# A change to a kernel

A Trainium2 kernel in Tile. Each change is traced through the code before it is run; then its result is given, and at the end why.

## The inputs

From the reference program:

~~~python
D_MODEL = 2048
BATCH = 1
SEQ = 512
DEPTH = 1
CHUNK = 64
Q_BLOCK = 128
SB_HEAD_DIM = 64
SB_WIDTH = D_MODEL // 2
SB_HEADS = SB_WIDTH // SB_HEAD_DIM
CONV_GROUP_DIM = 64
CONV_WIDTH = D_MODEL // 4
CONV_GROUPS = CONV_WIDTH // CONV_GROUP_DIM
CONV_KERNEL = 31
SG_HEAD_DIM = 128
SG_WIDTH = D_MODEL // 4
SG_HEADS = SG_WIDTH // SG_HEAD_DIM
SG_CHUNK = 128
D_MIX = SB_WIDTH + CONV_WIDTH + SG_WIDTH
D_IN_PROJ = 3 * SB_WIDTH + 2 * CONV_WIDTH + 2 * SG_WIDTH
D_FF = ((8 * D_MODEL // 3 + 255) // 256) * 256
FFN_CONV_KERNEL = 3
EPS = 1e-6
kernel_name = 'hybrid_sb_conformer_sgmlp_block'
_first_inputs = setup_inputs
_narrow_inputs = setup_inputs
~~~

The reference program's inputs, by name, type and shape:

~~~text
x: float32 [1, 512, 2048]
mix_norm: float32 [1, 2048]
w_in: float32 [1, 2048, 5120]
conv_w: float32 [1, 31, 512]
conv_b: float32 [1, 512]
conv_ln_g: float32 [1, 512]
conv_ln_b: float32 [1, 512]
sg_v_norm: float32 [1, 512]
sg_w: float32 [1, 4, 128, 128]
sg_b: float32 [1, 4, 128]
merge_norm: float32 [1, 2048]
w_out: float32 [1, 2048, 2048]
ffn_norm: float32 [1, 2048]
w_gate: float32 [1, 2048, 5632]
w_up: float32 [1, 2048, 5632]
ffn_conv_w: float32 [1, 3, 5632]
ffn_conv_b: float32 [1, 5632]
w_down: float32 [1, 5632, 2048]
final_norm: float32 [2048]
~~~

## The kernel

This version passes the check below.

~~~python
import math
from contextlib import ExitStack
import concourse.bass as bass
import concourse.tile as tile
from concourse import mybir
from concourse.masks import make_identity
from concourse._compat import with_exitstack
F32 = mybir.dt.float32
F32R = mybir.dt.float32r
AF = mybir.ActivationFunctionType
ALU = mybir.AluOpType
P = 128
S = 512
D = 2048
KT = D // P
NT = S // P
DFF = 5632
NF = DFF // P
SBW = 1024
O_K, O_V, O_CV, O_SG = 1024, 2048, 3072, 4096
CVW = 512
SGW = 512
TAPS = 31
EPS = 1e-6
SLACK = 1.0
GELU_C = math.sqrt(2.0 / math.pi)
class Issue:
    RATE = {"scalar": (0.2, 0.00083), "vector": (0.12, 0.00104), "gpsimd": (0.15, 0.0012)}
    OPS = {
        ("vector", "tensor_copy"): 0.00052, ("vector", "reciprocal"): 0.0064,
        ("gpsimd", "tensor_tensor"): 0.0024, ("scalar", "copy"): 0.00083,
    }
    def __init__(self, tc):
        nc = tc.nc
        self.tc = tc
        self.now = self.clock = 0.0
        self.free = {"scalar": 0.0, "vector": 0.0, "gpsimd": 0.0}
        self.tasks = []
        self.seq = 0
        self.scalar = _Engine(self, nc.scalar, "scalar")
        self.vector = _Engine(self, nc.vector, "vector")
        self.gpsimd = _Engine(self, nc.gpsimd, "gpsimd")
    def spawn(self, gen, delay=0.0):
        self.seq += 1
        self.tasks.append([self.now + delay, self.seq, gen])
    def _step(self, t):
        self.now = t[0]
        try:
            d = next(t[2])
            t[0] = self.now + max(d, 0.05)
        except StopIteration:
            self.tasks.remove(t)
        self.now = self.clock
    def pe(self, us):
        self.clock += us
        self.now = self.now + us
    def tick(self):
        self.now = self.clock
        while self.tasks:
            t = min(self.tasks, key=lambda t: (t[0], t[1]))
            if t[0] > self.clock:
                return
            self._step(t)
    def need(self, cond):
        while not cond():
            t = min(self.tasks, key=lambda t: (t[0], t[1]))
            self.clock = max(self.clock, t[0])
            self._step(t)
class _Engine:
    def __init__(self, issue, eng, name):
        self.issue, self.eng, self.name = issue, eng, name
    def __getattr__(self, op):
        f = getattr(self.eng, op)
        def call(*a, **k):
            out = k["out"] if "out" in k else a[0]
            n = 1
            for d in out.shape[1:]:
                n *= d
            fix, per = Issue.RATE[self.name]
            per = Issue.OPS.get((self.name, op), per)
            i = self.issue
            i.free[self.name] = max(i.free[self.name], i.now) + fix + per * n
            ins = f(*a, **k)
            if self.name == "scalar":
                i.tc.keep_in_program_order(ins)
            return i.free[self.name] - i.now + 0.1
        return call
@with_exitstack
def trunk_kernel(
    ctx: ExitStack,
    tc: tile.TileContext,
    x, mix_norm, w_in, conv_w, conv_b, conv_ln_g, conv_ln_b, sg_v_norm, sg_w, sg_b,
    merge_norm, w_out, ffn_norm, w_gate, w_up, ffn_conv_w, ffn_conv_b, w_down, final_norm,
    out,
):
    nc = tc.nc
    x, out = x[0], out[0]
    w_in, w_out, w_gate, w_up, w_down = w_in[0], w_out[0], w_gate[0], w_up[0], w_down[0]
    iss = Issue(tc)
    act_, vec, pool = iss.scalar, iss.vector, iss.gpsimd
    const = ctx.enter_context(tc.tile_pool(name="const", bufs=1))
    up_stage, mix_stage, gating_stage = ExitStack(), ExitStack(), ExitStack()
    act = up_stage.enter_context(tc.tile_pool(name="act", bufs=32))
    wp = mix_stage.enter_context(tc.tile_pool(name="wp", bufs=3))
    sb = gating_stage.enter_context(tc.tile_pool(name="sb", bufs=1))
    dram = ctx.enter_context(tc.tile_pool(name="dram", bufs=1, space=bass.MemoryType.DRAM))
    psum = ctx.enter_context(tc.tile_pool(name="psum", bufs=1, space=bass.MemoryType.PSUM))
    NS2K = 39
    def s2k(name, dt=F32):
        return sb.tile([P, S], dt, tag="s2k", bufs=NS2K, name=name)
    def mm(name):
        return psum.tile([P, S], F32, tag="mm", bufs=4, name=name)
    def zz(name):
        return psum.tile([P, S], F32, tag="zz", bufs=4, name=name)
    zfree = [4]
    def zget(name):
        while zfree[0] == 0:
            yield 0.3
        zfree[0] -= 1
        return zz(name)
    def zput():
        zfree[0] += 1
    def act_tile(name):
        return act.tile([P, S], F32R, tag="act", name=name)
    def matmul(o, lhsT, rhs, start, stop, f32=False):
        n = 1
        for d in rhs.shape[1:]:
            n *= d
        iss.pe(max(0.00042 * n * (4 if f32 else 1), 0.43 if f32 else 0.109))
        return nc.tensor.matmul(o, lhsT=lhsT, rhs=rhs, start=start, stop=stop, skip_group_check=True)
    def transpose(o, in_, identity):
        iss.pe(0.107)
        nc.tensor.transpose(out=o, in_=in_, identity=identity)
    def exp_ln_table():
        iss.free["scalar"] = max(iss.free["scalar"], iss.now) + 2.6
        tc.keep_in_program_order(nc.scalar.preload_act_table_set("natural_log_exp_and_others"))
    exp_ln_table()
    ident = const.tile([P, P], F32, name="ident")
    make_identity(nc, ident)
    rows_m = const.tile([16, P], F32, name="rows_m")
    nc.scalar.dma_start(out=rows_m, in_=mix_norm[0].rearrange("(k p) -> k p", p=P))
    def columns(rows, n, name):
        ps = zz(f"ps_{name}")
        transpose(ps[:, 0:n], rows, ident[0:n, 0:n])
        t = const.tile([P, n], F32, name=name)
        vec.tensor_copy(t, ps[:, 0:n])
        return t
    cols_m = columns(rows_m, 16, "cols_m")
    def gcol(i):
        return cols_m[:, i : i + 1] if i < 16 else cols_a[:, i - 16 : i - 15]
    ones_f = const.tile([P, P], F32, name="ones_f")
    pool.memset(ones_f, 1.0)
    neghalf = const.tile([P, 1], F32, name="neghalf")
    pool.memset(neghalf, -0.5)
    eps_t = const.tile([P, 1], F32, name="eps_t")
    pool.memset(eps_t, EPS)
    def wcols(src, c0, n=KT):
        return [(src, 4 * q, 4, c0, 256) for q in range(n // 4)]
    SB_KT = list(range(8))
    OUT_ORDER = list(range(8, 12)) + SB_KT + list(range(12, 16))
    plan = []
    for half in range(2):
        plan += wcols(w_in, O_CV + 256 * half) + wcols(w_in, O_CV + CVW + 256 * half)
    for g in range(4):
        for o in (O_V, 0, O_K):
            plan += wcols(w_in, o + 256 * g)
    for i in (2, 3, 0, 1):
        plan += wcols(w_in, O_SG + 256 * i)
    for nb in range(4):
        plan += [(w_out, OUT_ORDER[2 * i], 2, nb * S, S) for i in range(KT // 2)]
    NG = NF // 4
    last_plan = len(plan)
    raws, halves = {}, {}
    wpos = [0]
    def w_load(i):
        if i < len(plan):
            src, k0, nk, c0, ncol = plan[i]
            raws[i] = wp.tile([P, nk, ncol], F32, tag="raw", bufs=3, name="w_raw")
            nc.sync.dma_start(
                out=raws[i],
                in_=src[k0 * P : (k0 + nk) * P, c0 : c0 + ncol].rearrange("(k p) c -> p k c", p=P),
            )
    def split(hi, lo, src, hi_eng=None, lo_eng=None):
        if hi_eng is None:
            act_.copy(hi, src)
        else:
            hi_eng.tensor_copy(hi, src)
        return (lo_eng or vec).tensor_tensor(out=lo, in0=src, in1=hi.bitcast(F32), op=ALU.subtract)
    def w_split(j):
        i, s = divmod(j, 2)
        if i >= len(plan):
            return
        nk, ncol = plan[i][2] // 2, plan[i][4]
        hi = wp.tile([P, nk, ncol], F32R, tag="whi", bufs=4, name="w_hi")
        lo = wp.tile([P, nk, ncol], F32R, tag="wlo", bufs=4, name="w_lo")
        iss.now -= 1.5
        split(hi, lo, raws[i][:, s * nk : (s + 1) * nk, :])
        iss.now += 1.5
        halves[j] = (hi, lo)
        if s == 1:
            del raws[i]
            w_load(i + 3)
    def w_next():
        j = wpos[0]
        wpos[0] += 1
        return halves.pop(j)
    def w_ahead():
        if wpos[0] + 2 < 2 * last_plan:
            w_split(wpos[0] + 2)
    def mm3(o, lh, ll, rh, rl, first, last):
        matmul(o, lh, rh, first, False)
        matmul(o, lh, rl, False, False)
        return matmul(o, ll, rh, False, last)
    def proj_t(h, hook=None):
        banks = [mm("pt") for _ in range(2)]
        for kt in range(KT):
            kk = kt % 2
            if kk == 0:
                hi, lo = w_next()
            for m in range(2):
                cs = slice(m * P, (m + 1) * P)
                mm3(banks[m], hi[:, kk, cs], lo[:, kk, cs], h[kt][0], h[kt][1], kt == 0, kt == KT - 1)
                if m == 0:
                    iss.tick()
            if kk == 0:
                w_ahead()
            if hook:
                hook(kt)
            iss.tick()
        return banks
    def proj_n(h):
        banks = [mm("pn") for _ in range(2)]
        for kt in range(KT):
            kk = kt % 2
            if kk == 0:
                hi, lo = w_next()
            for tt in range(NT):
                ts_ = slice(tt * P, (tt + 1) * P)
                half = (tt % 2) * 256
                mm3(
                    banks[tt // 2][:, half : half + 256],
                    h[kt][0][:, ts_], h[kt][1][:, ts_], hi[:, kk, :], lo[:, kk, :],
                    kt == 0 and tt % 2 == 0, kt == KT - 1,
                )
                if tt == 1:
                    iss.tick()
            if kk == 0:
                w_ahead()
            iss.tick()
        return banks
    def rows_by_weight(banks, lhs, first, last, tick=True):
        hi, lo = w_next()
        for tt in range(NT):
            ts_ = slice(tt * P, (tt + 1) * P)
            end = mm3(banks[tt], lhs[0][:, ts_], lhs[1][:, ts_], hi[:, 0, :], lo[:, 0, :], first, last)
            if tt == 1:
                w_ahead()
                iss.tick()
        iss.tick()
        return end
    def rstd_cols(out_, in_, n):
        pool.tensor_scalar(out=out_, in0=in_, scalar1=1.0 / n, scalar2=EPS, op0=ALU.mult, op1=ALU.add)
        return pool.tensor_tensor(out=out_, in0=out_, in1=neghalf.to_broadcast(list(out_.shape)), op=ALU.pow)
    def rstd_wide(out_, ms):
        act_.activation(out_, ms, AF.Ln, bias=eps_t)
        yield act_.activation(out_, out_, AF.Exp, scale=-0.5)
        t = s2k("newton")
        yield pool.tensor_tensor(out=t, in0=out_, in1=out_, op=ALU.mult)
        w = vec.scalar_tensor_tensor(out=t, in0=ms, scalar=EPS, in1=t, op0=ALU.add, op1=ALU.mult)
        yield w
        zput()
        pool.tensor_scalar(out=t, in0=t, scalar1=-0.5, scalar2=1.5, op0=ALU.mult, op1=ALU.add)
        yield pool.tensor_tensor(out=out_, in0=out_, in1=t, op=ALU.mult)
    def pool_copy(out_, in_):
        return pool.tensor_scalar(out=out_, in0=in_, scalar1=1.0, scalar2=0.0, op0=ALU.mult, op1=ALU.add)
    def token_stats(name, junk_tile):
        ssq = const.tile([P, NT, 4], F32, name=f"ssq_{name}")
        rs = const.tile([P, NT], F32, name=f"rstd_{name}")
        def add(tt, b, src):
            act_.activation(junk_tile(), src, AF.Square, accum_out=ssq[:, tt, b : b + 1])
            return ssq[:, tt, b : b + 1]
        def finish_(tt):
            acc = ssq[:, tt, :]
            pool.tensor_tensor(out=acc[:, 0:2], in0=acc[:, 0:2], in1=acc[:, 2:4], op=ALU.add)
            pool.tensor_tensor(out=acc[:, 0:1], in0=acc[:, 0:1], in1=acc[:, 1:2], op=ALU.add)
            rstd_cols(rs[:, tt : tt + 1], acc[:, 0:1], D)
        return rs, add, finish_
    def token_row(rs, name):
        ps = zz("ps_row")
        for tt in range(NT):
            dg = const.tile([P, P], F32, tag="diag", bufs=2, name="diag")
            pool.tensor_scalar(
                out=dg, in0=ident, scalar1=rs[:, tt : tt + 1], scalar2=0.0, op0=ALU.mult, op1=ALU.add
            )
            matmul(ps[:, tt * P : (tt + 1) * P], ones_f, dg, True, True, f32=True)
        r = const.tile([P, S], F32, name=f"row_{name}")
        vec.tensor_copy(r, ps)
        return r
    def load_transposed(parts_, b, tag_fn, g0):
        res = []
        for c in range(4):
            ps = tag_fn("ps_tr")
            for tt in range(NT):
                transpose(ps[:, tt * P : (tt + 1) * P], parts_[tt][:, c * P : (c + 1) * P], ident)
            hi, lo = act_tile("hT_hi"), act_tile("hT_lo")
            g = gcol(g0 + 4 * b + c)
            act_.activation(hi, ps, AF.Copy, scale=g)
            vec.scalar_tensor_tensor(
                out=lo, in0=ps, scalar=g, in1=hi.bitcast(F32), op0=ALU.mult, op1=ALU.subtract
            )
            res.append((hi, lo))
        return res
    xblk = []
    for b in range(4):
        xblk.append([s2k(f"x_{b}_{tt}") for tt in range(NT)])
        for tt in range(NT):
            nc.sync.dma_start(out=xblk[b][tt], in_=x[tt * P : (tt + 1) * P, b * S : (b + 1) * S])
        if b < 3:
            w_load(b)
    rows_a = const.tile([48, P], F32, name="rows_a")
    for i, v in enumerate((merge_norm, ffn_norm)):
        nc.sync.dma_start(out=rows_a[16 * i : 16 * i + 16, :], in_=v[0].rearrange("(k p) -> k p", p=P))
    for i, v in enumerate((conv_b, conv_ln_g, conv_ln_b, sg_v_norm)):
        nc.sync.dma_start(out=rows_a[32 + 4 * i : 36 + 4 * i, :], in_=v[0].rearrange("(k p) -> k p", p=P))
    rows_c = const.tile([TAPS * 4, P], F32, name="rows_c")
    nc.sync.dma_start(out=rows_c, in_=conv_w[0].rearrange("k (c p) -> (k c) p", p=P))
    rows_f = [const.tile([2 * NF, P], F32, name=f"rows_f{i}") for i in range(2)]
    nc.sync.dma_start(out=rows_f[0], in_=ffn_conv_w[0, 0:2].rearrange("k (c p) -> (k c) p", p=P))
    nc.sync.dma_start(out=rows_f[1][0:NF, :], in_=ffn_conv_w[0, 2].rearrange("(c p) -> c p", p=P))
    nc.sync.dma_start(out=rows_f[1][NF : 2 * NF, :], in_=ffn_conv_b[0].rearrange("(c p) -> c p", p=P))
    sgb = const.tile([P, SGW], F32, name="sgb")
    nc.sync.dma_start(out=sgb, in_=sg_b[0].rearrange("h i -> (h i)").partition_broadcast(P))
    hT = load_transposed(xblk[0], 0, zz, 0)
    for j in range(3):
        w_split(j)
    def next_x(kt):
        if kt % 4 == 1 and kt < 12:
            hT.extend(load_transposed(xblk[kt // 4 + 1], kt // 4 + 1, zz, 0))
    cols_a, cols_c, cols_f = None, None, None
    def gains(kt):
        nonlocal cols_a, cols_c, cols_f
        if kt == 0:
            cols_a = columns(rows_a, 48, "cols_a")
            cols_c = columns(rows_c, TAPS * 4, "cols_c")
            cols_f = [columns(rows_f[i], 2 * NF, f"cols_f{i}") for i in range(2)]
    ones128 = const.tile([P, P], F32R, name="ones128")
    pool.tensor_scalar(out=ones128, in0=ones_f, scalar1=1.0 / 128, scalar2=0.0, op0=ALU.mult, op1=ALU.add)
    o64 = s2k("o64")[:, 0:P]
    pool.memset(o64, 0.0)
    pool.memset(o64[0:64, 0:64], 1.0 / 64)
    pool.memset(o64[64:128, 64:128], 1.0 / 64)
    ones64 = const.tile([P, P], F32R, name="ones64")
    pool_copy(ones64, o64)
    tri_f = s2k("tri_f")[:, 0:P]
    pool.memset(tri_f, -1.0)
    nc.gpsimd.affine_select(
        out=tri_f, in_=tri_f, pattern=[[-1, P]], base=0, channel_multiplier=1,
        compare_op=ALU.is_ge, fill=0.0,
    )
    tri = const.tile([P, P], F32R, name="tri")
    pool_copy(tri, tri_f)
    mask_f = s2k("mask_f")[:, 0 : 3 * P]
    pool.memset(mask_f, 0.0)
    nc.gpsimd.affine_select(
        out=mask_f[:, 0 : 2 * P].rearrange("p (n c) -> p n c", n=2),
        in_=mask_f[:, 0 : 2 * P].rearrange("p (n c) -> p n c", n=2),
        pattern=[[0, 2], [1, P]], base=0, channel_multiplier=-1, compare_op=ALU.is_gt, fill=-1e30,
    )
    mask = const.tile([P, 3 * P], F32R, name="mask")
    pool_copy(mask, mask_f)
    ident_r = const.tile([P, P], F32R, name="ident_r")
    pool_copy(ident_r, ident)
    negones = const.tile([P, P], F32R, name="negones")
    pool.tensor_scalar(out=negones, in0=ones_f, scalar1=-1.0, scalar2=0.0, op0=ALU.mult, op1=ALU.add)
    rstd1, add1, fin1 = token_stats("x", lambda: s2k("junk"))
    row1 = [None]
    def stats_x():
        for tt in range(NT):
            for b in range(4):
                add1(tt, b, xblk[b][tt])
                yield 0.7
            fin1(tt)
        yield 2.0
        row1[0] = token_row(rstd1, "x")
    iss.spawn(stats_x())
    Yn = [None] * KT
    def col_sum(o, ones, t):
        hi, lo = s2k("cs_hi", F32R), s2k("cs_lo", F32R)
        yield split(hi, lo, t, hi_eng=vec) + SLACK
        matmul(o, ones, hi, True, False)
        matmul(o, ones, lo, False, True)
        yield 0.2
    def finish(kt, Y, ones):
        sq = s2k("sq")
        yield act_.activation(sq, Y, AF.Square)
        ss = yield from zget("ss")
        yield from col_sum(ss, ones, sq)
        yield from rstd_wide(sq, ss)
        yn = s2k("Yn")
        yield vec.scalar_tensor_tensor(
            out=yn, in0=Y, scalar=gcol(16 + kt), in1=sq, op0=ALU.mult, op1=ALU.mult
        )
        Yn[kt] = yn
    def conv_tile(ct, h):
        acc = s2k("cv_acc")
        def tap(k):
            return cols_c[:, 4 * k + ct : 4 * k + ct + 1]
        yield vec.tensor_scalar(
            out=acc, in0=h, scalar1=tap(TAPS - 1), scalar2=gcol(48 + ct), op0=ALU.mult, op1=ALU.add
        )
        for k in range(TAPS - 2, -1, -1):
            sh = TAPS - 1 - k
            yield vec.scalar_tensor_tensor(
                out=acc[:, sh:S], in0=h[:, 0 : S - sh], scalar=tap(k), in1=acc[:, sh:S], op0=ALU.mult, op1=ALU.add
            )
        return acc
    def conv_norm(acc):
        mu = yield from zget("mu")
        yield from col_sum(mu, ones64, acc)
        w = vec.tensor_tensor(out=acc, in0=acc, in1=mu, op=ALU.subtract)
        yield w
        zput()
        sq = s2k("cv_sq")
        yield act_.activation(sq, acc, AF.Square)
        var = yield from zget("var")
        yield from col_sum(var, ones64, sq)
        yield from rstd_wide(sq, var)
        yield pool.tensor_tensor(out=acc, in0=acc, in1=sq, op=ALU.mult)
    conv_in, conv_out = [], []
    def conv_worker():
        for ct in range(4):
            while len(conv_in) <= ct:
                yield 1.0
            acc = yield from conv_tile(ct, conv_in[ct])
            yield from conv_norm(acc)
            conv_out.append(acc)
        for ct in range(4):
            w = act_.activation(
                conv_out[ct], conv_out[ct], AF.Silu, bias=gcol(56 + ct), scale=gcol(52 + ct)
            )
        exp_ln_table()
        yield w
        for ct in range(4):
            yield from finish(8 + ct, conv_out[ct], ones64)
    def glu(a, s):
        for m in range(2):
            w = act_.activation(s[m], s[m], AF.Sigmoid)
        exp_ln_table()
        yield w
        for m in range(2):
            yield pool.tensor_tensor(out=a[m], in0=a[m], in1=s[m], op=ALU.mult)
            conv_in.append(a[m])
    iss.spawn(conv_worker())
    def by_row(banks, name):
        res = [s2k(name) for _ in banks]
        for m, t in enumerate(res):
            w = vec.tensor_tensor(out=t, in0=banks[m], in1=row1[0], op=ALU.mult)
        return res, w
    for half in range(2):
        banks = proj_t(hT, next_x if half == 0 else None)
        if half == 0:
            gains(0)
            iss.need(lambda: row1[0] is not None)
        a_sb, _ = by_row(banks, "cv_a")
        g_sb, w = by_row(proj_t(hT), "cv_g")
        iss.spawn(glu(a_sb, g_sb), w)
    def evac_v(banks):
        tiles = []
        for tt in range(NT):
            vf = sb.tile([P, 256], F32, tag="vf", bufs=2, name="vf")
            src = banks[tt // 2][:, (tt % 2) * 256 : (tt % 2) * 256 + 256]
            act_.activation(vf, src, AF.Copy, scale=rstd1[:, tt : tt + 1])
            v = sb.tile([P, 4, 2, 64], F32R, tag="v", bufs=8, name="v")
            vfr = vf.rearrange("p (h d) -> p h d", h=4)
            act_.copy(v[:, :, 0, :], vfr)
            vec.tensor_tensor(out=v[:, :, 1, :], in0=vfr, in1=v[:, :, 0, :].bitcast(F32), op=ALU.subtract)
            tiles.append(v)
        return tiles
    HALF = [(slice(0, 64), slice(64, 128)), (slice(64, 128), slice(0, 64))]
    heads_in = []
    def stack_q(f, i):
        a, b = HALF[i]
        qt = s2k("qt", F32R)
        yield act_.copy(qt[a, :], f[a, :])
        yield vec.tensor_tensor(out=qt[b, :], in0=f[a, :], in1=qt[a, :].bitcast(F32), op=ALU.subtract)
        return qt
    def stack_k(f, i):
        a, b = HALF[i]
        k1, k2 = s2k("k1", F32R), s2k("k2", F32R)
        yield act_.copy(k1[a, :], f[a, :])
        pool_copy(k1[b, :], k1[a, :].bitcast(F32))
        yield vec.tensor_tensor(out=k2[a, :], in0=f[a, :], in1=k1[a, :].bitcast(F32), op=ALU.subtract)
        yield pool_copy(k2[b, :], k2[a, :].bitcast(F32)) + SLACK
        return k1, k2
    def stack_group(qf, kf, v):
        for hl in range(4):
            q = yield from stack_q(qf[hl // 2], hl % 2)
            k = yield from stack_k(kf[hl // 2], hl % 2)
            heads_in.append((q, k, v))
            while len(heads_in) > started[0] + 1:
                yield 1.0
    started, merged = [0], [0]
    SEGS = {"C": ((3, 0, 256), (2, 256, 256)), "B": ((1, 0, 128),), "A": ((0, 0, 0),)}
    REAL = {"C": slice(128, 512), "B": slice(0, 384), "A": slice(0, 512)}
    class Head:
        pass
    def scores(hd, bank):
        z = hd.z[bank] = yield from zget("z_" + bank)
        for n, (j, c, t0) in enumerate(SEGS[bank]):
            ks = slice(j * P, (j + 1) * P)
            o = z[:, c : c + S - t0]
            matmul(o, hd.k[0][:, ks], hd.q[:, t0:S], n == 0, False)
            matmul(o, hd.k[1][:, ks], hd.q[:, t0:S], False, False)
        c = REAL[bank].start
        matmul(z[:, c : c + 256], ident_r, mask[:, 0:256] if bank == "C" else mask[:, 128:384], False, False)
    def add_later(hd, bank, e):
        if bank == "C":
            o, prev, real = e[:, 384:512], e[:, 128:256], slice(256, 512)
        else:
            o, prev, real = e[:, 128:384], hd.sp["C"][:, 256:512], slice(0, 384)
        yield vec.tensor_tensor(out=o, in0=o, in1=prev, op=ALU.add)
        sh, sl = s2k("lt_hi", F32R), s2k("lt_lo", F32R)
        yield split(sh[:, real], sl[:, real], e[:, real]) + SLACK
        hd.later = (sh, sl)
        hd.summed.append(bank)
    def bank_chain(hd, bank):
        yield from scores(hd, bank)
        z, segs, real = hd.z[bank], SEGS[bank], REAL[bank]
        yield 0.2
        e = s2k("e")
        act_.activation(e[:, real], z[:, real], AF.Abs)
        act_.activation(e[:, real], e[:, real], AF.Exp, scale=-1.0)
        yield act_.activation(e[:, real], e[:, real], AF.Ln, bias=1.0)
        yield vec.scalar_tensor_tensor(
            out=e[:, real], in0=z[:, real], scalar=0.0, in1=e[:, real], op0=ALU.max, op1=ALU.add
        )
        sh, sl = s2k("sp_hi", F32R), s2k("sp_lo", F32R)
        if bank == "C":
            pool.memset(sh[:, 0:P].bitcast(F32), 0.0)
            pool.memset(sl[:, 0:P].bitcast(F32), 0.0)
        yield act_.copy(sh[:, real], e[:, real])
        w = vec.tensor_tensor(out=sl[:, real], in0=e[:, real], in1=sh[:, real].bitcast(F32), op=ALU.subtract)
        yield w + SLACK
        while len(hd.summed) < "CBA".index(bank):
            yield 0.3
        for part in (sh, sl):
            for j, c, t0 in segs:
                w = S - t0
                matmul(z[:, c : c + w], tri, part[:, c : c + w], False, False)
        c, w, c0 = {"C": (256, 256, 0), "B": (128, 256, 256), "A": (128, 384, 0)}[bank]
        for part in (sh, sl) if bank == "C" else hd.later:
            matmul(z[:, c : c + w], negones, part[:, c0 : c0 + w], False, False)
        hd.sp[bank] = e
        if bank != "A":
            iss.spawn(add_later(hd, bank, e))
        yield 0.2
        wt = s2k("w")
        hd.exps += 1
        w = act_.activation(wt[:, real], z[:, real], AF.Exp)
        yield w
        zput()
        wh, wl = s2k("wt_hi", F32R), s2k("wt_lo", F32R)
        if bank == "C":
            pool.memset(wh[:, 0:P].bitcast(F32), 0.0)
            pool.memset(wl[:, 0:P].bitcast(F32), 0.0)
        yield split(wh[:, real], wl[:, real], wt[:, real], hi_eng=vec) + SLACK
        if bank == "C":
            hd.av = yield from zget("av")
        while hd.av is None:
            yield 0.3
        for pi, part in enumerate((wh, wl)):
            for n, (j, c, t0) in enumerate(segs):
                matmul(
                    hd.av[:, t0:S], hd.v[j][:, hd.h % 4].rearrange("p a d -> p (a d)"), part[:, c : c + S - t0],
                    bank == "C" and n == 0 and pi == 0, False,
                )
        hd.done += 1
    ypairs = {}
    def merge_av(hd):
        while hd.done < 3:
            yield 0.3
        if hd.h % 2 == 0:
            ypairs[hd.h // 2] = s2k("ypair")
        y = ypairs[hd.h // 2]
        a, b = HALF[hd.h % 2]
        yield 0.2
        yield act_.copy(y[a, :], hd.av[b, :])
        w = vec.tensor_tensor(out=y[a, :], in0=y[a, :], in1=hd.av[a, :], op=ALU.add)
        merged[0] += 1
        yield w
        zput()
        if hd.h % 2 == 1:
            yield from finish(hd.h // 2, y, ones64)
    def attention_worker():
        for h in range(16):
            while len(heads_in) <= h:
                yield 1.0
            started[0] += 1
            hd = Head()
            hd.h, (hd.q, hd.k, hd.v) = h, heads_in[h]
            hd.z, hd.sp, hd.exps, hd.done, hd.av, hd.summed = {}, {}, 0, 0, None, []
            for i, bank in enumerate("CBA"):
                iss.spawn(bank_chain(hd, bank), 1.4 * i)
            iss.spawn(merge_av(hd), 1.0)
            while hd.av is None:
                yield 0.3
    iss.spawn(attention_worker())
    for g in range(4):
        banks = proj_n(hT)
        iss.need(lambda: merged[0] >= 4 * (g - 1))
        v = evac_v(banks)
        banks = proj_t(hT)
        qf = [s2k("q_f") for _ in range(2)]
        for m in range(2):
            vec.scalar_tensor_tensor(
                out=qf[m], in0=banks[m], scalar=0.125, in1=row1[0], op0=ALU.mult, op1=ALU.mult
            )
        kf, w = by_row(proj_t(hT), "k_f")
        iss.spawn(stack_group(qf, kf, v), w)
    wst = const.tile([P, 4, P], F32, name="wst")
    wraw = s2k("wraw")
    nc.scalar.dma_start(out=wraw.rearrange("p (h j) -> p h j", h=4), in_=sg_w[0].rearrange("h i j -> i h j"))
    def gate_weights():
        yield 6.0
        ps = yield from zget("ps_ws")
        for h in range(4):
            transpose(ps[:, h * P : (h + 1) * P], wraw[:, h * P : (h + 1) * P], ident)
        yield 0.2
        w = vec.tensor_copy(wst, ps.rearrange("p (h i) -> p h i", h=4))
        yield w
        zput()
        pool.memset(wst[64:128, :, 0:64], 0.0)
    iss.spawn(gate_weights())
    mixed = [None] * 4
    def gate_v(half):
        st = sb.tile([P, NT, 2], F32, tag="sgst", bufs=2, name="sgst")
        for tt in range(NT):
            dst = vn[tt][:, 256 * half : 256 * half + 256]
            for i in range(2):
                junk = sb.tile([P, P], F32, tag="sgj", bufs=2, name="sgj")
                w = act_.activation(junk, dst[:, i * P : (i + 1) * P], AF.Square, accum_out=st[:, tt, i : i + 1])
        yield w
        yield rstd_cols(st, st, P)
        for tt in range(NT):
            for i in range(2):
                sl = vn[tt][:, (2 * half + i) * P : (2 * half + i + 1) * P]
                w = vec.tensor_scalar(out=sl, in0=sl, scalar1=st[:, tt, i : i + 1], scalar2=None, op0=ALU.mult)
            yield w
        for h in (2 * half, 2 * half + 1):
            mx = yield from zget("mixed")
            for n in range(NT):
                matmul(
                    mx[:, n * P : (n + 1) * P], vn[n][:, h * P : (h + 1) * P], wst[:, h, :], True, True, f32=True
                )
            yield 0.2
            Y = s2k("sg_y")
            w = vec.scalar_tensor_tensor(
                out=Y.rearrange("p (n i) -> p n i", n=NT), in0=mx.rearrange("p (n i) -> p n i", n=NT),
                scalar=gcol(60 + h), in1=sgb[:, None, h * P : (h + 1) * P].to_broadcast([P, NT, P]),
                op0=ALU.mult, op1=ALU.add,
            )
            yield w
            zput()
            mixed[h] = Y
    def gate_u(half, u):
        for i in range(2):
            h = 2 * half + i
            while mixed[h] is None:
                yield 0.3
            yield vec.tensor_tensor(out=mixed[h], in0=mixed[h], in1=u[i], op=ALU.mult)
            iss.spawn(finish(12 + h, mixed[h], ones128))
    vn = [s2k("sg_v") for _ in range(NT)]
    for half in range(2):
        banks = proj_n(hT)
        for tt in range(NT):
            dst = vn[tt][:, 256 * half : 256 * half + 256]
            src = banks[tt // 2][:, (tt % 2) * 256 : (tt % 2) * 256 + 256]
            w = act_.activation(dst, src, AF.Gelu_apprx_tanh, scale=rstd1[:, tt : tt + 1])
        exp_ln_table()
        iss.spawn(gate_v(half), w)
    yT = {}
    def out_operand(kt):
        iss.need(lambda: Yn[kt] is not None)
        hi, lo = act_tile("yT_hi"), act_tile("yT_lo")
        split(hi, lo, Yn[kt])
        yT[kt] = (hi, lo)
    def first_operands(kt):
        if kt in (4, 7, 10, 13):
            out_operand(OUT_ORDER[len(yT)])
    for half in range(2):
        u, _ = by_row(proj_t(hT, first_operands if half else None), "sg_u")
        for t in u:
            w = act_.activation(t, t, AF.Gelu_apprx_tanh)
        exp_ln_table()
        iss.spawn(gate_u(half, u), w)
    rstd2, add2, fin2 = token_stats("x1", lambda: tmp("junk"))
    x1 = [[None] * NT for _ in range(4)]
    x1_dram = [[dram.tile([P, S], F32, name=f"x1_{nb}_{tt}") for tt in range(NT)] for nb in range(4)]
    def right_pool(stage, name, **k):
        return stage.enter_context(tc.tile_pool(name=name, bufs=1, side="right", reuse_waits="tile", **k))
    x1_stage = ExitStack()
    def open_up_stage():
        nonlocal tmp_pool, raw_pool, x1_pool, act2
        gating_stage.close()
        tmp_pool = right_pool(up_stage, "tmp")
        raw_pool = right_pool(up_stage, "raw")
        act2 = right_pool(up_stage, "act2")
        x1_pool = right_pool(x1_stage, "x1")
    tmp_pool = raw_pool = x1_pool = act2 = None
    def tmp(name):
        return tmp_pool.tile([P, S], F32, tag="tmp", bufs=12, name=name)
    groups = [(w, 256 * fp) for fp in range(NF // 2) for w in (w_gate, w_up)]
    blk = {}
    def blk_load(g):
        if g < len(groups):
            src, c0 = groups[g]
            for h in range(2):
                for q in range(2):
                    t = raw_pool.tile([P, 4, 256], F32, tag="raw", bufs=6, name="b_raw")
                    k0 = (8 * h + 4 * q) * P
                    nc.sync.dma_start(
                        out=t, in_=src[k0 : k0 + 4 * P, c0 : c0 + 256].rearrange("(k p) c -> p k c", p=P)
                    )
                    blk[g, h, q] = t
    HT = S // 2
    R, fa, late = {}, {}, [0]
    def r_tile(name, first=False):
        if first:
            return act2.tile([P, S], F32R, tag="ra", bufs=16, name=name)
        late[0] += 1
        if late[0] <= 32:
            return act_tile(name)
        return act2b.tile([P, S], F32R, tag="rb", bufs=8, name=name)
    def turned(kt, tag_fn, name):
        ps = tag_fn("ps_tr")
        for tt in range(NT):
            transpose(ps[:, tt * P : (tt + 1) * P], x1[kt // 4][tt][:, (kt % 4) * P : (kt % 4 + 1) * P], ident)
        f = tmp(name)
        act_.activation(f, ps, AF.Copy, scale=gcol(32 + kt))
        return f
    def halves_of(t):
        return t[:, 0:HT], t[:, HT:S]
    def build_a(j, tag_fn):
        fa[j] = f = turned(j, tag_fn, "f_a")
        hi, lo = r_tile("ra_hi", True), r_tile("ra_lo", True)
        f0, f1 = halves_of(f)
        for at, name in enumerate(("R11", "T1")):
            if at:
                vec.tensor_tensor(out=f0, in0=f1, in1=f0, op=ALU.subtract)
            h, l = halves_of(hi)[at], halves_of(lo)[at]
            split(h, l, f0)
            R[name, j] = (h, l)
    def build_b(j, tag_fn):
        f, t = turned(j + 8, tag_fn, "f_b"), tmp("t_b")
        t1, r12 = halves_of(fa.pop(j))
        r21, r22 = halves_of(f)
        t2, t3 = halves_of(t)
        hi, lo = r_tile("rb_hi"), r_tile("rb_lo")
        split(hi, lo, f)
        R["R21", j], R["R22", j] = zip(halves_of(hi), halves_of(lo))
        pool.tensor_tensor(out=t3, in0=r22, in1=r12, op=ALU.subtract)
        vec.tensor_tensor(out=t2, in0=r22, in1=t1, op=ALU.subtract)
        hi, lo = r_tile("rc_hi"), r_tile("rc_lo")
        split(hi, lo, t)
        R["T2", j], R["T3", j] = zip(halves_of(hi), halves_of(lo))
        vec.tensor_tensor(out=r21, in0=r21, in1=t2, op=ALU.subtract)
        h, l = halves_of(r_tile("rd"))
        split(h, l, r21)
        R["T4", j] = (h, l)
    WHEN = {1: {3: 0, 6: 1, 9: 2, 12: 3}, 2: {3: 4, 6: 5, 9: 6, 12: 7}, 3: {6: 0, 9: 1, 12: 2, 14: 3}}
    for nb in range(4):
        tag_fn, other = (mm, zz) if nb % 2 == 0 else (zz, mm)
        banks = [tag_fn("po") for _ in range(NT)]
        for n, kt in enumerate(OUT_ORDER):
            if nb == 0 and n + 4 < KT:
                out_operand(OUT_ORDER[n + 4])
            rows_by_weight(banks, yT[kt], n == 0, n == KT - 1)
            if nb == 0 and n == KT - 5:
                open_up_stage()
            if n in WHEN.get(nb, ()):
                (build_b if nb == 3 else build_a)(WHEN[nb][n], other)
            if n == KT - 5:
                for tt in range(NT):
                    x1[nb][tt] = x1_pool.tile([P, S], F32, tag="x1", bufs=8, name="x1")
                    nc.sync.dma_start(out=x1[nb][tt], in_=x[tt * P : (tt + 1) * P, nb * S : (nb + 1) * S])
        for tt in range(NT):
            vec.tensor_tensor(out=x1[nb][tt], in0=x1[nb][tt], in1=banks[tt], op=ALU.add)
            add2(tt, nb, x1[nb][tt])
            nc.sync.dma_start(out=x1_dram[nb][tt], in_=x1[nb][tt])
        if nb == 2:
            blk_load(0)
    mix_stage.close()
    sp = up_stage.enter_context(tc.tile_pool(name="split", bufs=1, reuse_waits="tile"))
    SEQ = (
        ("L11", "R11"), ("S1", "T1"), ("L12", "R21"), ("S3", "T3"), ("S2", "T2"), ("S4", "R22"), ("L22", "T4"),
    )
    UNITS = [(g, i, q) for g in range(len(groups)) for i in range(7) for q in range(2)]
    sums, parts = {}, {}
    def raw_block(g, name, q):
        return blk[g, int(name[2]) - 1, q][:, :, (int(name[1]) - 1) * P : int(name[1]) * P]
    def operand(g, name, q):
        return raw_block(g, name, q) if name[0] == "L" else sums[g, name, q]
    SUMS = {
        "S1": ("L21", "L22", ALU.add), "S3": ("L11", "L21", ALU.subtract),
        "S2": ("S1", "L11", ALU.subtract), "S4": ("L12", "S2", ALU.subtract),
    }
    def make_sum(n):
        g, i, q = UNITS[n]
        name = SEQ[i][0]
        if name in SUMS:
            a, b, op = SUMS[name]
            if g == 1 and name == "S1":
                t = tmp("b_sum").rearrange("p (k c) -> p k c", k=4)
            else:
                t = sp.tile([P, 4, P], F32, tag="sum", bufs=5, name="b_sum")
            pool.tensor_tensor(out=t, in0=operand(g, a, q), in1=operand(g, b, q), op=op)
            sums[g, name, q] = t
    def make_split(n):
        g, i, q = UNITS[n]
        if i == 0 and q == 0 and g > 0:
            blk_load(g + 1)
        hi = sp.tile([P, 4, P], F32R, tag="bhi", bufs=5, name="b_hi")
        lo = sp.tile([P, 4, P], F32R, tag="blo", bufs=4, name="b_lo")
        src = operand(g, SEQ[i][0], q)
        if SEQ[i][0] in SUMS:
            hp = zz("b_hp").rearrange("p (k c) -> p k c", k=4)
            act_.copy(hi, src)
            act_.copy(hp.bitcast(F32R), src)
            vec.tensor_tensor(out=lo, in0=src, in1=hp, op=ALU.subtract)
        else:
            split(hi, lo, src)
        parts[n] = (hi, lo)
    def fcol(k, f):
        return cols_f[k // 2][:, (k % 2) * NF + f : (k % 2) * NF + f + 1]
    t_dram = [dram.tile([P, S], F32, name=f"t_{f}") for f in range(NF)]
    sil = {}
    def gate_out(f, c):
        vec.tensor_tensor(out=c, in0=c, in1=row2, op=ALU.mult)
        s = tmp("ff_c")
        yield
        act_.activation(s, c, AF.Identity, bias=fcol(3, f), scale=fcol(2, f))
        yield
        for k in (1, 0):
            sh = 2 - k
            vec.scalar_tensor_tensor(
                out=s[:, sh:S], in0=c[:, 0 : S - sh], scalar=fcol(k, f), in1=s[:, sh:S],
                op0=ALU.mult, op1=ALU.add,
            )
            yield
        yield
        act_.activation(s, s, AF.Silu)
        yield
        pool.tensor_tensor(out=s, in0=s, in1=row2, op=ALU.mult)
        sil[f] = s
    def up_out(f, c):
        yield
        pool.tensor_tensor(out=c, in0=c, in1=sil.pop(f), op=ALU.mult)
        nc.sync.dma_start(out=t_dram[f], in_=c)
    AHEAD, SUM_AHEAD = 4, 6
    banks_of, outs_of = {}, {}
    def product(n):
        g, i, q = UNITS[n]
        if g not in banks_of:
            b1, b2 = mm("pt"), mm("pt")
            banks_of[g] = (*halves_of(b1), *halves_of(b2))
            outs_of[g] = (tmp("ff_g0"), tmp("ff_g1"))
        X, Y, Z1, Z2 = banks_of[g]
        acc = (X, Z1, Y, Z2, X, Z1, Z2)[i]
        hi, lo = parts.pop(n)
        for kk in range(4):
            rh, rl = R[SEQ[i][1], 4 * q + kk]
            mm3(acc, hi[:, kk, :], lo[:, kk, :], rh, rl, i < 2 and q == 0 and kk == 0, q == 1 and kk == 3)
        if q == 0:
            return
        (c11, c12), (c21, c22) = (halves_of(c) for c in outs_of[g])
        f0 = 2 * (g // 2)
        out_fn = gate_out if g % 2 == 0 else up_out
        if i == 2:
            act_.copy(c11, X)
            vec.tensor_tensor(out=c11, in0=c11, in1=Y, op=ALU.add)
        elif i == 3:
            vec.tensor_copy(c22, Z1)
            vec.tensor_tensor(out=c22, in0=c22, in1=Z2, op=ALU.add)
        elif i == 4:
            u_of[g] = tmp("ff_u")[:, 0:HT]
            act_.copy(u_of[g], X)
            vec.tensor_tensor(out=c22, in0=c22, in1=u_of[g], op=ALU.add)
        elif i == 5:
            vec.tensor_tensor(out=c12, in0=u_of[g], in1=Z1, op=ALU.add)
            out_steps.append(out_fn(f0, outs_of[g][0]))
        elif i == 6:
            vec.tensor_tensor(out=c21, in0=u_of[g], in1=Z2, op=ALU.add)
            out_steps.append(out_fn(f0 + 1, outs_of[g][1]))
    u_of = {}
    out_steps = []
    def run_steps():
        for st in list(out_steps):
            if next(st, st) is st:
                out_steps.remove(st)
    order = list(range(len(UNITS)))
    order[:28] = [*range(0, 4), *range(14, 18), *range(4, 14), *range(18, 28)]
    for n in range(SUM_AHEAD):
        make_sum(order[n])
    blk_load(1)
    for n in range(AHEAD):
        make_split(order[n])
    for j in range(4, 8):
        build_b(j, zz)
        if j == 5:
            x1_stage.close()
            act2b = right_pool(up_stage, "act2b")
    for tt in range(NT):
        fin2(tt)
    row2 = token_row(rstd2, "x1")
    for n, u in enumerate(order):
        if n + SUM_AHEAD < len(order):
            make_sum(order[n + SUM_AHEAD])
        if n + AHEAD < len(order):
            make_split(order[n + AHEAD])
        product(u)
        run_steps()
    while out_steps:
        run_steps()
    up_stage.close()
    d_stage = ctx.enter_context(ExitStack())
    dp = d_stage.enter_context(tc.tile_pool(name="down", bufs=1, reuse_waits="tile"))
    dplan = [(f, nb) for kg in range(4) for nb in range(4) for f in range(10 * kg, 10 * kg + 10, 2)]
    dplan += [(f, nb) for nb in range(4) for f in (40, 42)]
    n_steps = 2 * 16 * 5
    raw_d, halves_d, t_parts = {}, {}, {}
    def dn_load(i):
        if i < len(dplan):
            f, nb = dplan[i]
            raw_d[i] = dp.tile([P, 2, S], F32, tag="raw", bufs=4, name="w_raw")
            nc.sync.dma_start(
                out=raw_d[i],
                in_=w_down[f * P : (f + 2) * P, nb * S : (nb + 1) * S].rearrange("(k p) c -> p k c", p=P),
            )
    def big(name):
        return dp.tile([P, S], F32R, tag="big", bufs=52, name=name)
    def dn_split(j):
        i, s = divmod(j, 2)
        if i >= len(dplan):
            return
        if j < n_steps:
            hi = dp.tile([P, S], F32R, tag="whi", bufs=4, name="w_hi")
            lo = dp.tile([P, S], F32R, tag="wlo", bufs=4, name="w_lo")
        else:
            hi, lo = big("w_hi"), big("w_lo")
        split(hi, lo, raw_d[i][:, s, :])
        halves_d[j] = (hi, lo)
        if s == 1:
            del raw_d[i]
            dn_load(i + 4)
    t_raw = {}
    def t_load(f):
        if f < NF:
            t_raw[f] = dp.tile([P, S], F32, tag="t_raw", bufs=4, name="t_raw")
            nc.sync.dma_start(out=t_raw[f], in_=t_dram[f])
    def t_split(f):
        if f < NF:
            hi, lo = big("t_hi"), big("t_lo")
            split(hi, lo, t_raw.pop(f))
            t_parts[f] = (hi, lo)
            t_load(f + 4)
    for f in range(4):
        t_load(f)
        dn_load(f)
    t_next = 0
    for _ in range(4):
        t_split(t_next)
        t_next += 1
    for j in range(3):
        dn_split(j)
    x1 = [[dp.tile([P, S], F32, name=f"x2_{nb}_{tt}") for tt in range(NT)] for nb in range(4)]
    j = 0
    n_last = n_steps
    for kg in range(4):
        for nb in range(4):
            banks = [(mm if nb % 2 else zz)("pd") for _ in range(NT)]
            if kg == 0:
                for tt in range(NT):
                    nc.sync.dma_start(out=x1[nb][tt], in_=x1_dram[nb][tt])
            for f in range(10 * kg, 10 * kg + 10):
                if t_next < min(NF, 10 * kg + 24) and (t_next < 10 * kg + 10 or j % 2 == 0):
                    t_split(t_next)
                    t_next += 1
                if j + 3 < n_steps:
                    dn_split(j + 3)
                elif n_last < 2 * len(dplan):
                    dn_split(n_last)
                    n_last += 1
                hi, lo = halves_d.pop(j)
                j += 1
                for tt in range(NT):
                    ts_ = slice(tt * P, (tt + 1) * P)
                    th, tl = t_parts[f]
                    mm3(banks[tt], th[:, ts_], tl[:, ts_], hi, lo, f == 10 * kg, f == 10 * kg + 9)
            for tt in range(NT):
                vec.tensor_tensor(out=x1[nb][tt], in0=x1[nb][tt], in1=banks[tt], op=ALU.add)
    gain = [dp.tile([P, S], F32, name=f"gain{nb}") for nb in range(4)]
    for nb in range(4):
        nc.sync.dma_start(out=gain[nb], in_=final_norm[nb * S : (nb + 1) * S].partition_broadcast(P))
    rstd3, add3, _ = token_stats("o", lambda: dp.tile([P, S], F32, tag="junk", bufs=2, name="junk"))
    ms3 = const.tile([P, NT, 4], F32, name="ms3")
    for tt in range(NT):
        ts_ = slice(tt * P, (tt + 1) * P)
        for nb in range(4):
            bank = mm("pl") if tt % 2 == 0 else zz("pl")
            for f in range(4):
                while n_last <= min(n_steps + 4 * nb + f + 3, n_steps + 15):
                    dn_split(n_last)
                    n_last += 1
                hi, lo = halves_d[n_steps + 4 * nb + f]
                th, tl = t_parts[NF - 4 + f]
                mm3(bank, th[:, ts_], tl[:, ts_], hi, lo, f == 0, f == 3)
            o = x1[nb][tt]
            vec.tensor_tensor(out=o, in0=o, in1=bank, op=ALU.add)
            ss = add3(tt, nb, o)
            pool.tensor_scalar(
                out=ms3[:, tt, nb : nb + 1], in0=ss, scalar1=1.0 / D,
                scalar2=ms3[:, tt, nb - 1 : nb] if nb else EPS, op0=ALU.mult, op1=ALU.add,
            )
            vec.tensor_tensor(out=o, in0=o, in1=gain[nb], op=ALU.mult)
        r = rstd3[:, tt : tt + 1]
        pool.tensor_tensor(out=r, in0=ms3[:, tt, 3:4], in1=neghalf, op=ALU.pow)
        for nb in range(4):
            o = x1[nb][tt]
            if nb % 2 == 0:
                vec.tensor_scalar(out=o, in0=o, scalar1=r, scalar2=None, op0=ALU.mult)
            else:
                act_.activation(o, o, AF.Copy, scale=r)
            nc.sync.dma_start(out=out[ts_, nb * S : (nb + 1) * S], in_=o)
_INS = ['x', 'mix_norm', 'w_in', 'conv_w', 'conv_b', 'conv_ln_g', 'conv_ln_b', 'sg_v_norm', 'sg_w', 'sg_b',
        'merge_norm', 'w_out', 'ffn_norm', 'w_gate', 'w_up', 'ffn_conv_w', 'ffn_conv_b', 'w_down', 'final_norm']
_OUTS = [((1, 512, 2048), 'float32')]
def kernel(**inputs):
    import numpy as _np
    import concourse.bacc as _bacc
    import concourse.tile as _tile
    from concourse import mybir as _mybir
    from concourse.bass_utils import run_bass_kernel_spmd as _run
    nc = _bacc.Bacc("TRN2", target_bir_lowering=False, num_devices=1)
    arrays, args = {}, []
    for name in _INS:
        a = _np.ascontiguousarray(inputs[name])
        arrays[f"in_{name}_dram"] = a
        args.append(nc.dram_tensor(f"in_{name}_dram", a.shape, _mybir.dt.from_np(a.dtype), kind="ExternalInput").ap())
    for i, (shape, dtype) in enumerate(_OUTS):
        dt = _mybir.dt.from_np(_np.dtype(dtype))
        args.append(nc.dram_tensor(f"out_{i}_dram", shape, dt, kind="ExternalOutput").ap())
    with _tile.TileContext(nc) as tc:
        trunk_kernel(tc, *args)
    r = _run(nc, [arrays], core_ids=[0])
    got = tuple(r.results[0][f"out_{i}_dram"] for i in range(len(_OUTS)))
    return got[0]
~~~

## The check

Each version is built for the chip and then run in the instruction-level simulator with its race detector on. The run must end, and the outputs must be finite and agree with the reference within bounds. A version can fail by a data race, a semaphore race, a deadlock, NaN or inf, wrong values, a read of memory that it has not written, or a refusal by the build. The simulator fills memory that was never written with NaN and refuses most reads of bytes that still belong to an earlier tile. Tile gives a tile its slot at its first write; tiles of one tag take their slots in the order in which the code first writes them, while other ready work may be reordered; a deadlock over slots is found when the kernel is built. The race detector takes semaphore waits and drains, with what follows from them, as order. Queue order serves between TensorE's matmuls and transposes, except in the row-tile case below; on another engine it does not order a compute instruction's write after an earlier compute instruction's read, whatever the distance. It also counts as data races, when nothing orders them, two engines on one PSUM bank and 32-partition quadrant, reads included; two matmuls from different row tiles of one tiling mode into one bank and quadrant; and two Pool instructions in which different Q7 cores both read or both write the same 16 partitions, the cores being counted from each operand's start partition. A wait on an engine's compute instruction covers its earlier compute instructions. Most reads of SBUF or PSUM bytes last written under another tensor's name are refused, padding included.

## Change 1, to the kernel above

~~~diff
--- before.py
+++ after.py
@@ -698,14 +698,13 @@
     x1_dram = [[dram.tile([P, S], F32, name=f"x1_{nb}_{tt}") for tt in range(NT)] for nb in range(4)]
     def right_pool(stage, name, **k):
         return stage.enter_context(tc.tile_pool(name=name, bufs=1, side="right", reuse_waits="tile", **k))
-    x1_stage = ExitStack()
     def open_up_stage():
         nonlocal tmp_pool, raw_pool, x1_pool, act2
         gating_stage.close()
         tmp_pool = right_pool(up_stage, "tmp")
         raw_pool = right_pool(up_stage, "raw")
         act2 = right_pool(up_stage, "act2")
-        x1_pool = right_pool(x1_stage, "x1")
+        x1_pool = right_pool(up_stage, "x1")
     tmp_pool = raw_pool = x1_pool = act2 = None
     def tmp(name):
         return tmp_pool.tile([P, S], F32, tag="tmp", bufs=12, name=name)
@@ -730,7 +729,7 @@
         late[0] += 1
         if late[0] <= 32:
             return act_tile(name)
-        return act2b.tile([P, S], F32R, tag="rb", bufs=8, name=name)
+        return x1_pool.tile([P, S], F32R, tag="x1", bufs=8, name=name)
     def turned(kt, tag_fn, name):
         ps = tag_fn("ps_tr")
         for tt in range(NT):
@@ -767,7 +766,7 @@
         h, l = halves_of(r_tile("rd"))
         split(h, l, r21)
         R["T4", j] = (h, l)
-    WHEN = {1: {3: 0, 6: 1, 9: 2, 12: 3}, 2: {3: 4, 6: 5, 9: 6, 12: 7}, 3: {6: 0, 9: 1, 12: 2, 14: 3}}
+    WHEN = {1: {3: 0, 6: 1, 9: 2, 12: 3}, 2: {3: 4, 6: 5, 9: 6, 12: 7}, 3: {2: 0, 5: 1, 8: 2, 11: 3}}
     for nb in range(4):
         tag_fn, other = (mm, zz) if nb % 2 == 0 else (zz, mm)
         banks = [tag_fn("po") for _ in range(NT)]
@@ -785,7 +784,8 @@
                     nc.sync.dma_start(out=x1[nb][tt], in_=x[tt * P : (tt + 1) * P, nb * S : (nb + 1) * S])
         for tt in range(NT):
             vec.tensor_tensor(out=x1[nb][tt], in0=x1[nb][tt], in1=banks[tt], op=ALU.add)
-            add2(tt, nb, x1[nb][tt])
+            if nb < 3:
+                add2(tt, nb, x1[nb][tt])
             nc.sync.dma_start(out=x1_dram[nb][tt], in_=x1[nb][tt])
         if nb == 2:
             blk_load(0)
@@ -809,7 +809,7 @@
         name = SEQ[i][0]
         if name in SUMS:
             a, b, op = SUMS[name]
-            if g == 1 and name == "S1":
+            if g == 1 and (name == "S1" or (name, q) == ("S3", 0)):
                 t = tmp("b_sum").rearrange("p (k c) -> p k c", k=4)
             else:
                 t = sp.tile([P, 4, P], F32, tag="sum", bufs=5, name="b_sum")
@@ -863,7 +863,6 @@
         if g not in banks_of:
             b1, b2 = mm("pt"), mm("pt")
             banks_of[g] = (*halves_of(b1), *halves_of(b2))
-            outs_of[g] = (tmp("ff_g0"), tmp("ff_g1"))
         X, Y, Z1, Z2 = banks_of[g]
         acc = (X, Z1, Y, Z2, X, Z1, Z2)[i]
         hi, lo = parts.pop(n)
@@ -872,6 +871,10 @@
             mm3(acc, hi[:, kk, :], lo[:, kk, :], rh, rl, i < 2 and q == 0 and kk == 0, q == 1 and kk == 3)
         if q == 0:
             return
+        if i < 2:
+            return
+        if g not in outs_of:
+            outs_of[g] = (tmp("ff_g0"), tmp("ff_g1"))
         (c11, c12), (c21, c22) = (halves_of(c) for c in outs_of[g])
         f0 = 2 * (g // 2)
         out_fn = gate_out if g % 2 == 0 else up_out
@@ -898,26 +901,37 @@
             if next(st, st) is st:
                 out_steps.remove(st)
     order = list(range(len(UNITS)))
-    order[:28] = [*range(0, 4), *range(14, 18), *range(4, 14), *range(18, 28)]
+    order[:28] = [
+        *range(0, 4), *range(14, 18), 4, 6, 18, 20, 5, *range(7, 14), 19, *range(21, 28),
+    ]
+    assert sorted(order[:28]) == list(range(28))
     for n in range(SUM_AHEAD):
         make_sum(order[n])
     blk_load(1)
     for n in range(AHEAD):
         make_split(order[n])
-    for j in range(4, 8):
-        build_b(j, zz)
-        if j == 5:
-            x1_stage.close()
-            act2b = right_pool(up_stage, "act2b")
-    for tt in range(NT):
-        fin2(tt)
-    row2 = token_row(rstd2, "x1")
+    build_b(4, zz)
+    build_b(5, zz)
+    row2 = None
+    def more_rows(n):
+        nonlocal row2
+        if n == 0:
+            build_b(6, zz)
+        elif n == 1:
+            for tt in range(NT):
+                add2(tt, 3, x1[3][tt])
+            build_b(7, zz)
+        elif n == 6:
+            for tt in range(NT):
+                fin2(tt)
+            row2 = token_row(rstd2, "x1")
     for n, u in enumerate(order):
         if n + SUM_AHEAD < len(order):
             make_sum(order[n + SUM_AHEAD])
         if n + AHEAD < len(order):
             make_split(order[n + AHEAD])
         product(u)
+        more_rows(n)
         run_steps()
     while out_steps:
         run_steps()
~~~

### Trace

1. Hunks in order.
 - `x1_stage` goes; pool "x1" enters `up_stage`.
 - `r_tile`: late tiles 33 to 40 come from tag "x1" (8 slots), no longer from "act2b".
 - `WHEN[3]`: `build_b` 0..3 move to n = 2, 5, 8, 11 (tags act, tmp, mm).
 - `add2` is skipped for nb = 3.
 - `make_sum`: S3 of g = 1, q = 0 moves to tag tmp.
 - `product`: early return for i < 2; `outs_of` is allocated at i = 2, q = 1.
 - `order[:28]` is re-listed.
 - `build_b(6)`, `build_b(7)`, the nb = 3 statistics and `row2` move into `more_rows`.

2. Names and pool nesting. Does anything still use `x1_stage` or `act2b`? The diff removes every printed use. The right side opens tmp, raw, act2, x1 in `up_stage`, and the left opens act, split; closing in reverse gives split, x1, act2, raw, tmp, act, which nests on each side. "act2b" was 8 x 2 KiB, opened once x1's 8 x 2 KiB was closed, so the total does not grow.

3. Does `build_b` at n = 2 find act slots? act has 32 slots, and `yT` fills all 32 (16 kt x hi, lo). In nb = 3 the last use of a yT pair is its own `rows_by_weight`, which precedes the `WHEN` call. After n = 2, three pairs give 6 slots and `build_b(0)` takes 5. After n = 5: 12 against 10. After n = 8: 18 against 15. After n = 11: 24 against 20. Each release lies earlier in the code than the first write that needs it.

4. Operands there: j = 0..3 turns kt = 8..11, that is `x1[2]`, completed after nb = 2. The banks are `other` = mm; nb = 2's mm banks were read by its adds. tmp holds eight f_a plus f_b and t_b, 10 of 12. At n = 11 `build_b(3)` precedes the new `x1[3]` tiles, which take `x1[1]`'s slots; `x1[1]` was last read by `build_a` 4..7 in nb = 2, its store and its statistics.

5. The late tiles. Each `build_b` makes five; after j = 0..5, 30 are used. j = 6 takes numbers 31 and 32 in act and 33..35 in x1; j = 7 takes 36..40 in x1. For j = 6 the four `x1[2]` slots are free (build_b 0..3, add2 and the store are all earlier). For j = 7, one is left and four must come from `x1[3]`. Is any reader of `x1[3]` later? `add2(tt, 3, x1[3][tt])` stands just before `build_b(7, zz)`, and `turned(15)` transposes before the first `r_tile`. So the four free in time. Both uses are `[P, S]` at 4 bytes and the new tile is written in full by `split` before its matmul. This closes without a cycle.

6. Positions in the new order: 0-3: units 0-3; 4-7: 14-17; 8: 4; 9: 6; 10: 18; 11: 20; 12: 5; 13-19: 7-13; 20: 19; 21-27: 21-27. It is a permutation of 28. R needs: units 0..3 and 14..17 use R11, T1 (`build_a`, all done). Units 4, 6, 18, 20 are q = 0 and use R21 and T3 for j = 0..3. The first q = 1 user of a `build_b` result is unit 5 at n = 12; `build_b(7)` is at n = 1. No lookup misses.

7. PSUM groups. X and Y share b1, Z1 and Z2 share b2. first_mm occurs at i = 0 and i = 1 only, each before any other write of that group in its bank; Y and Z2 then overwrite where bits are clear, as the Trainium skill's PSUM page describes. Units 4, 6, 5, 7: at unit 5 X has i = 0 complete and Y is complete; at unit 7 Z1 and Z2 are complete. i = 4 adds to X only after unit 5's read. For g = 1, 18 and 20 precede 19 and 21 in banks of their own. mm holds exactly four banks.

8. Slot cycle through raw. "raw" has 6 slots; `blk_load(0)` takes 4, `blk_load(1)` finds 2. The g = 1 tile h1q0 waits for a g = 0 tile, yet `make_sum(16)` (S1, needs L22 of g = 1) stands at n = 0. What frees one? blk[0,0,0] is read by split 0, S1 q0, S3 q0 (made at n = 3) and S2 q0 (n = 8). The three sums are Pool work whose inputs are loaded, and Pool work that is ready may go first. Sum tag order: S1q0, S1q1, S3q0, S3q1, S2q0. That is exactly five slots, with none needing a release. So blk[0,0,0] frees and S1 g1 q0 can be written.

9. Next, h1q1 for `make_sum(17)` at n = 1 needs blk[0,0,1], hence S2 q1, the sixth sum tile. It takes S1 q0's slot, whose readers are S2 q0 and split of unit 2, done in the prologue. The live five become S1q1, S3q0, S3q1, S2q0, S2q1. Had S3 g1 q0 (position 11) stayed in "sum", it would stand before S3q1 and push S2 beyond the slots; the tmp clause removes it.

10. Scalar is kept in program order. Does it block this chain? At n = 0 `build_b(6)` needs tmp tile f_b, queued behind S1 g1 q0; at n = 1 `build_b(7)` and the junk tiles are behind S1 g1 q1. The chain of steps 8 and 9 uses only scalar copies of prologue splits 0..3, which precede them. Those splits need four blo, four bhi and zz banks freed by the nb = 3 adds. The x1 stores come before `blk_load(1)` in the code, so they do not depend on its wait either. No cycle closes.

11. tmp count afterwards: after `build_b(5)`: f_a 6 and 7. n = 0: S1 makes 3, then two more, 5, falling to 2. n = 1: S1 q1, transient junk, then `build_b(7)`; at most 9 even with four junks and the two of build_b. n = 5: S3 g1 makes 3. n = 12: outs make at most 5, ff_u and two ff_c bring 8 by n = 19. S1 of g1 is last read by S2 at n = 16 and 17. At n = 20 g1's outs arrive after those releases. Twelve is never exceeded.

12. Sum tag in code order from n = 7: S1 x 2, S3q1, S2q0 is 4 at n = 8; later S4 and g1's S3q1 enter with S1 and S2 of g0 released. bhi keeps 5; blo's fifth `lo` waits for product(n), whose parts are split four earlier and whose R tiles come from n <= 1. The wait is on PE work that needs nothing behind it.

13. Statistics: `ssq` columns for nb = 3 are written at n = 1 and `fin2` runs at n = 6, then `token_row`. The first reader of `row2` is `gate_out` after unit 11, n = 17. `nonlocal row2` binds the variable that `gate_out` closes over. `x1` is rebound only after `up_stage.close()`. The removed i < 2 path had no side effect beyond allocation; `outs_of[g]` exists from i = 2, q = 1, before i = 3's use.

14. Weighing: no stale read, missing key or changed arithmetic was found. The riskiest place is the raw/sum/tmp slot chain, which fits exactly; it is closed by `(name, q) == ("S3", 0)` moving that tile to tmp. Next is `x1[3]`'s reuse, closed by the `add2` loop preceding `build_b(7, zz)`. A deadlock would be the likeliest failure if the scheduler orders otherwise; a pass is expected.

Verdict before the run: it passes the check (chance of passing: 85 in 100).

### Result

The version passed the check. It also gave the right result on a Trainium2 chip.

## Why change 1 passed

A near version deadlocked:

~~~text
DeadlockException: Deadlock detected!
Tile b_raw_7777 (needed by I-7778, InstDMACopy from kernel.py::720) is waiting for a slot of tag 'raw' of pool 'raw' (bufs=6); all of that tag's slots are held by b_raw_7353, b_raw_7355, b_raw_7357, b_raw_7359, b_raw_7773, b_raw_7775.
Tile b_sum_8086 (needed by I-8087, InstTensorTensor from kernel.py::83) is waiting for a slot of tag 'sum' of pool 'split' (bufs=5); all of that tag's slots are held by b_sum_7769, b_sum_7771, b_sum_7961, b_sum_7999, b_sum_8066.
If the tiles on a line above must be live at the same time, raise bufs= for their tag or give some of them another tag.
  line 1066, in kernel: with _tile.TileContext(nc) as tc:
~~~

From that version to this one:

~~~diff
--- before.py
+++ after.py
@@ -810,5 +810,5 @@
         if name in SUMS:
             a, b, op = SUMS[name]
-            if g == 1 and name == "S1":
+            if g == 1 and (name == "S1" or (name, q) == ("S3", 0)):
                 t = tmp("b_sum").rearrange("p (k c) -> p k c", k=4)
             else:
~~~

Two groups of raw blocks need eight slots of tag `raw`, which has six. The third load of `blk_load(1)` therefore waits until `blk[0,0,0]` is released, and its last reader is S2 of g = 0, q = 0. Scalar runs in program order. `build_b(6)` needs a tmp tile whose first write follows S1 of g = 1, which needs that load, so the later Scalar splits wait behind it. S2 must get its `sum` slot before any of them runs.

In this version the `sum` order is S1 q0, S1 q1, S3 q0, S3 q1, S2 q0: five tiles in five slots. `(name, q) == ("S3", 0)` keeps it so, by sending g = 1's S3 q0 to tmp.

In the near version that tile is fourth in `sum`. `b_sum_8086` then waits behind five held tiles, by creation order likely the two S1, S3 q0, g = 1's S3 q0 (`b_sum_7999`) and S3 q1. S2 q0 is itself a reader of S1 q0, and the S3 tiles still owe splits on the blocked Scalar queue. `b_raw_7777`, likely g = 1's h1 q0, waits for S2, which closes the cycle. The rule comes from the check: slots go by first write, in code order within a tag.

The trace in hindsight. Steps 8 to 10 decided it. Step 9's remark that the tile left in "sum" would "push S2 beyond the slots" is the near version's deadlock. One false count: step 11, "bring 8 by n=19". In code order S3 of g = 1 is split at n = 7 and its S1 tiles are last read at n = 16 and 17, so two outs, one `ff_u` and two `ff_c` make 5. Twelve still suffices. Step 12 also errs in saying that S4 enters with S2 of g = 0 released: S4 reads S2, so at n = 10 S2 q0, S2 q1 and S4 q0 are live, which is three of five slots and still fits. The pass settles step 14's doubt about another schedule order for the program as built; the chip run separately gave the right result.

To carry over. When work is reordered across groups that share a slot tag, list that tag's first writes in code order and check that the tile whose reads release another full tag gets its slot without a release that waits on it.
